# Program-order chaining of TensorE work in the attention phase, with finer interleaving of scores, value projections, transposes and probability-times-value products

A Trainium2 kernel in Tile, reviewed for correctness before it was run.

## The reference

~~~python
import jax, jax.numpy as jnp
from jax import lax
import numpy as np
D_MODEL = 1024
BATCH = 1
SEQ = 512
DEPTH = 2
N_CONV_LAYERS = DEPTH // 2
N_ATTN_LAYERS = DEPTH - N_CONV_LAYERS
CONV_WIDTH = 3
HEAD_DIM = 64
N_HEADS = D_MODEL // HEAD_DIM
BRANCHES = ((128, 1), (512, 4), (2048, 16))
N_BRANCHES = len(BRANCHES)
Q_WIDTH = N_BRANCHES * N_HEADS * HEAD_DIM
D_FF = -(-8 * D_MODEL // (3 * 256)) * 256
ROPE_THETA = 10000.0
RMS_EPS = 1e-6
NEG_INF = -1e30
kernel_name = "yoco_shortconv_dilated_attention_trunk"
def rms_norm(x, g):
    xf = x.astype(jnp.float32)
    y = xf * lax.rsqrt(jnp.mean(xf * xf, axis=-1, keepdims=True) + RMS_EPS)
    return (y * g.astype(jnp.float32)).astype(x.dtype)
def rope(t, positions):
    half = HEAD_DIM // 2
    inv_freq = ROPE_THETA ** (-jnp.arange(half, dtype=jnp.float32) / half)
    ang = positions.astype(jnp.float32)[..., None] * inv_freq
    cos = jnp.cos(ang)[:, :, None, :]
    sin = jnp.sin(ang)[:, :, None, :]
    t1 = t[..., :half].astype(jnp.float32)
    t2 = t[..., half:].astype(jnp.float32)
    out = jnp.concatenate([t1 * cos - t2 * sin, t2 * cos + t1 * sin], axis=-1)
    return out.astype(t.dtype)
def short_conv_mixer(x, w_in, conv_w, w_out):
    b_gate, c_gate, h = jnp.split(x @ w_in, 3, axis=-1)
    u = c_gate * h
    rhs = conv_w[:, None, :].astype(u.dtype)
    conv = lax.conv_general_dilated(
        u, rhs, window_strides=(1,), padding=[(CONV_WIDTH - 1, 0)],
        dimension_numbers=("NWC", "WIO", "NWC"), feature_group_count=u.shape[-1])
    return (b_gate * conv) @ w_out
def swiglu(x, w_gate_up, w_down):
    g, u = jnp.split(x @ w_gate_up, 2, axis=-1)
    return (jax.nn.silu(g) * u) @ w_down
def dilated_branch(q, k, v, window, dilation):
    band = window // dilation
    B, S, H, Dh = q.shape
    chunk = dilation * band
    Sp = -(-S // chunk) * chunk
    nb = Sp // chunk
    pad = ((0, 0), (0, Sp - S), (0, 0), (0, 0))
    def to_blocks(t):
        t = jnp.pad(t, pad).reshape(B, nb, band, dilation, H, Dh)
        return t.transpose(0, 3, 4, 1, 2, 5)
    def with_prev(t):
        prev = jnp.pad(t, ((0, 0), (0, 0), (0, 0), (1, 0), (0, 0), (0, 0)))[:, :, :, :-1]
        return jnp.concatenate([prev, t], axis=4)
    qb = to_blocks(q * (HEAD_DIM ** -0.5))
    kk = with_prev(to_blocks(k))
    vv = with_prev(to_blocks(v))
    s = jnp.einsum("brhnqd,brhnkd->brhnqk", qb, kk).astype(jnp.float32)
    qi = jnp.arange(band)[:, None]
    kj = jnp.arange(2 * band)[None, :]
    dist = qi + band - kj
    in_band = (dist >= 0) & (dist <= band)
    has_prev = (kj >= band)[None] | (jnp.arange(nb)[:, None, None] > 0)
    mask = in_band[None] & has_prev
    s = jnp.where(mask, s, NEG_INF)
    m = jnp.max(s, axis=-1)
    p = jnp.exp(s - m[..., None])
    l = jnp.sum(p, axis=-1)
    o = jnp.einsum("brhnqk,brhnkd->brhnqd", p, vv.astype(jnp.float32)) / l[..., None]
    lse = m + jnp.log(l)
    o = o.transpose(0, 3, 4, 1, 2, 5).reshape(B, Sp, H, Dh)[:, :S]
    lse = lse.transpose(0, 3, 4, 1, 2).reshape(B, Sp, H)[:, :S]
    return o, lse
def dilated_attention_mixer(x, positions, k_sh, v_sh, w_q, w_o):
    B, S, _ = x.shape
    q = (x @ w_q).reshape(B, S, N_BRANCHES * N_HEADS, HEAD_DIM)
    q = rope(q, positions).reshape(B, S, N_BRANCHES, N_HEADS, HEAD_DIM)
    outs, lses = [], []
    for g, (window, dilation) in enumerate(BRANCHES):
        o, lse = dilated_branch(q[:, :, g], k_sh[:, :, g], v_sh[:, :, g], window, dilation)
        outs.append(o)
        lses.append(lse)
    wts = jax.nn.softmax(jnp.stack(lses, axis=0), axis=0)
    o = jnp.einsum("gbsh,gbshd->bshd", wts, jnp.stack(outs, axis=0))
    return o.astype(x.dtype).reshape(B, S, N_HEADS * HEAD_DIM) @ w_o
def shared_kv(h, positions, kv_norm, w_kv):
    B, S, _ = h.shape
    kv = (rms_norm(h, kv_norm) @ w_kv).reshape(B, S, 2, N_BRANCHES * N_HEADS, HEAD_DIM)
    k = rope(kv[:, :, 0], positions).reshape(B, S, N_BRANCHES, N_HEADS, HEAD_DIM)
    v = kv[:, :, 1].reshape(B, S, N_BRANCHES, N_HEADS, HEAD_DIM)
    return k, v
def setup_inputs(seed: int = 0) -> dict:
    key = jax.random.key(seed)
    ks = jax.random.split(key, 20)
    f32 = jnp.float32
    def w(k, shape, fan_in):
        return jax.random.normal(k, shape, f32) * (fan_in ** -0.5)
    def gain(k, shape):
        return 1.0 + 0.05 * jax.random.normal(k, shape, f32)
    x = jax.random.normal(ks[0], (BATCH, SEQ, D_MODEL), f32)
    offset = jax.random.randint(ks[1], (BATCH, 1), 0, 4096, dtype=jnp.int32)
    positions = offset + jnp.arange(SEQ, dtype=jnp.int32)[None, :]
    nA, nB = N_CONV_LAYERS, N_ATTN_LAYERS
    return {
        "x": x,
        "positions": positions,
        "mix_norm_pre": gain(ks[2], (DEPTH, D_MODEL)),
        "mix_norm_post": gain(ks[3], (DEPTH, D_MODEL)),
        "ffn_norm_pre": gain(ks[4], (DEPTH, D_MODEL)),
        "ffn_norm_post": gain(ks[5], (DEPTH, D_MODEL)),
        "ffn_w_gate_up": w(ks[6], (DEPTH, D_MODEL, 2 * D_FF), D_MODEL),
        "ffn_w_down": w(ks[7], (DEPTH, D_FF, D_MODEL), D_FF),
        "conv_w_in": w(ks[8], (nA, D_MODEL, 3 * D_MODEL), D_MODEL),
        "conv_w": w(ks[9], (nA, CONV_WIDTH, D_MODEL), CONV_WIDTH),
        "conv_w_out": w(ks[10], (nA, D_MODEL, D_MODEL), D_MODEL),
        "kv_norm": gain(ks[11], (D_MODEL,)),
        "w_kv": w(ks[12], (D_MODEL, 2 * Q_WIDTH), D_MODEL),
        "w_q": w(ks[13], (nB, D_MODEL, Q_WIDTH), D_MODEL),
        "w_o": w(ks[14], (nB, N_HEADS * HEAD_DIM, D_MODEL), N_HEADS * HEAD_DIM),
    }
def reference(x, positions, mix_norm_pre, mix_norm_post, ffn_norm_pre, ffn_norm_post,
              ffn_w_gate_up, ffn_w_down, conv_w_in, conv_w, conv_w_out,
              kv_norm, w_kv, w_q, w_o):
    h = x
    for layer in range(DEPTH):
        if layer == N_CONV_LAYERS:
            k_sh, v_sh = shared_kv(h, positions, kv_norm, w_kv)
        hn = rms_norm(h, mix_norm_pre[layer])
        if layer < N_CONV_LAYERS:
            y = short_conv_mixer(hn, conv_w_in[layer], conv_w[layer], conv_w_out[layer])
        else:
            j = layer - N_CONV_LAYERS
            y = dilated_attention_mixer(hn, positions, k_sh, v_sh, w_q[j], w_o[j])
        h = h + rms_norm(y, mix_norm_post[layer])
        f = swiglu(rms_norm(h, ffn_norm_pre[layer]), ffn_w_gate_up[layer], ffn_w_down[layer])
        h = h + rms_norm(f, ffn_norm_post[layer])
    return h
_drawn_inputs = setup_inputs
def setup_inputs(seed=0):
    import zlib
    import numpy as np
    out = dict(_drawn_inputs(seed))
    spreads = {}
    factors = {}
    for name, (base, spread) in spreads.items():
        noise = np.random.default_rng([zlib.crc32(name.encode()), seed]).standard_normal(out[name].shape)
        drawn = base * np.exp(spread * noise) if base else spread * noise
        out[name] = __import__('jax').numpy.asarray(drawn.astype(out[name].dtype))
    for name, factor in factors.items():
        out[name] = (out[name] * factor).astype(out[name].dtype)
    return out
~~~

## The kernel before

This version passed the check below.

~~~python
from contextlib import ExitStack, contextmanager, nullcontext
import concourse.bass as bass
import concourse.tile as tile
from concourse import mybir
from concourse._compat import with_exitstack
F32 = mybir.dt.float32
F32R = mybir.dt.float32r
BF16 = mybir.dt.bfloat16
I32 = mybir.dt.int32
U32 = mybir.dt.uint32
AF = mybir.ActivationFunctionType
ALU = mybir.AluOpType
P = 128
T = 512
NT = T // P
D = 1024
KT = D // P
DFF = 2816
NF = DFF // P
HD = 64
NH = 16
NB = 3
QW = NB * NH * HD
NG = 4
EPS = 1e-6
LINE = 256
MAGIC = 12582912.0
RS = (27.0 / 1024.0) ** (1.0 / 15.0)
PI_IN = 3.1415925
TWO_PI = (6.28125, 0.0019350051879882812, 3.0199159819573507e-07)
@with_exitstack
def trunk(
    ctx: ExitStack,
    tc: tile.TileContext,
    x: bass.AP,
    positions: bass.AP,
    mix_norm_pre: bass.AP,
    mix_norm_post: bass.AP,
    ffn_norm_pre: bass.AP,
    ffn_norm_post: bass.AP,
    ffn_w_gate_up: bass.AP,
    ffn_w_down: bass.AP,
    conv_w_in: bass.AP,
    conv_w: bass.AP,
    conv_w_out: bass.AP,
    kv_norm: bass.AP,
    w_kv: bass.AP,
    w_q: bass.AP,
    w_o: bass.AP,
    consts: bass.AP,
    out: bass.AP,
):
    nc = tc.nc
    PSUM = bass.MemoryType.PSUM
    keep = ctx.enter_context(tc.tile_pool(name="keep", bufs=1))
    wp = ctx.enter_context(tc.tile_pool(name="wp", bufs=2))
    dram = ctx.enter_context(tc.tile_pool(name="dram", bufs=2, space=bass.MemoryType.DRAM))
    psum = ctx.enter_context(tc.tile_pool(name="psum", bufs=4, space=PSUM))
    xp = [keep.tile([P, KT * T], F32R, name=n, align_bytes=LINE) for n in ("xh", "xl")]
    xh, xl = (t.rearrange("p (t k n) -> p t k n", t=NT, n=P) for t in xp)
    zh, zl = (t.rearrange("p (k r j) -> p k r j", k=KT, r=4) for t in xp)
    TJ = P // 4
    h = keep.tile([P, NT, D], F32, name="h")
    ident = keep.tile([P, P], F32, name="ident")
    cst = keep.tile([P, 576], F32, name="cst")
    invf, sgn = cst[:, 0:1], cst[:, 1:2]
    maskA, maskB = cst[:, 2:258], cst[:, 258:514]
    cos = keep.tile([P, T], F32, name="cos")
    sin = keep.tile([P, T], F32, name="sin")
    cols = keep.tile([P, 64], F32, name="cols")
    taps, gq, gkv = cols[:, 0:24], cols[:, 24:32], cols[:, 32:40]
    mhalf = keep.tile([P, 1], F32, name="mhalf")
    nc.vector.memset(mhalf, -0.5)
    def bank(tag, name):
        return psum.tile([P, T], F32, tag=tag, name=name)
    def split(hi, lo, src):
        return [nc.scalar.copy(hi, src).ins,
                nc.vector.tensor_tensor(lo, src, hi.bitcast(F32), ALU.subtract).ins]
    latest = []
    def load(src, a, b):
        raw = wp.tile([P, a, b], F32, tag="raw", name="raw")
        latest[:] = [nc.sync.dma_start(raw, src).ins]
        return raw
    def parts(src, gain=None, pool=wp, bufs=6):
        _, a, b = src.shape
        wh = pool.tile([P, a, b], F32R, tag="wh", name="wh", bufs=bufs, align_bytes=LINE)
        wl = pool.tile([P, a, b], F32R, tag="wl", name="wl", bufs=bufs, align_bytes=LINE)
        if gain is not None:
            for i in range(0, a, a // 2):
                ks = slice(i, i + a // 2)
                g = gain[:, ks].rearrange("p (a x) -> p a x", x=1)
                nc.vector.tensor_tensor(
                    src[:, ks], src[:, ks], g.broadcast_to([P, a // 2, b]), ALU.mult)
        split(wh, wl, src)
        return wh, wl
    def load_cols(w, c0):
        return load(w[:, c0:c0 + 256].rearrange("(k p) n -> p k n", p=P), KT, 256)
    def feature_mm(jobs, t0, t1, attn):
        outs = []
        for ps, _ in jobs:
            if attn:
                ps = ps.rearrange("p (r j) -> p r j", r=4)[:, :, t0 * TJ:t1 * TJ]
            else:
                ps = ps[:, t0 * P:t1 * P].rearrange("p (t n) -> p t n", n=P)
            outs.append(ps)
        x = [z[:, :, :, t0 * TJ:t1 * TJ] for z in (zh, zl)] if attn else [
            z[:, t0:t1].rearrange("p t k n -> p k t n") for z in (xh, xl)]
        todo = [(k, p) for k in range(KT) for p in range(3)]
        if t1 - t0 < NT:
            todo.sort(key=lambda kp: kp[1])
        for i, (k, p) in enumerate(todo):
            for ps, (_, (wh, wl)) in zip(outs, jobs):
                nc.tensor.matmul(ps, (wh, wl, wh)[p][:, k, :], x[p == 2][:, k],
                                 start=i == 0, stop=i == len(todo) - 1)
    @contextmanager
    def behind(marks):
        with ExitStack() as stack:
            for m in marks:
                stack.enter_context(tc.issue_after(m))
            yield
    def feature_mms(makers, between=None, attn=False, marks=((),) * 4):
        half = NT // 2
        if between is None:
            pairs = [m() for m in makers]
            for i in range(0, len(pairs), 2):
                feature_mm(pairs[i:i + 2], 0, NT, attn)
            return [ps for ps, _ in pairs]
        pairs = []
        for i in range(len(makers)):
            if i % 2 == 0:
                for m, mark in zip(makers[i:i + 2], marks[i:i + 2]):
                    with behind(mark):
                        pairs.append(m())
            feature_mm([pairs[i]], 0, half, attn)
            for f in between[i]:
                f()
        for i in range(0, len(pairs), 2):
            feature_mm(pairs[i:i + 2], half, NT, attn)
        return [ps for ps, _ in pairs]
    def makers(tag, raw, gain=None):
        return [lambda j=j: (bank(tag, tag + "f"), parts(raw[:, :, j * P:(j + 1) * P], gain))
                for j in range(2)]
    def token_mm(outs, ah, al, wh, wl, first, last):
        for i, o in enumerate(outs):
            nc.tensor.matmul(o, ah, wh[i], start=first, stop=False)
        for i, o in enumerate(outs):
            nc.tensor.matmul(o, ah, wl[i], start=False, stop=False)
        for i, o in enumerate(outs):
            mm = nc.tensor.matmul(o, al, wh[i], start=False, stop=last)
        return mm.ins
    HALF = [slice(0, 512), slice(512, 1024)]
    def square(pool, y, ssq, junk=None):
        if junk is not None:
            return nc.vector.tensor_tensor_reduce(
                junk, y, y, 1.0 / 1024.0, 0.0, ALU.mult, ALU.add, ssq).ins
        junk = pool.tile([P, 512], BF16, tag="junk", name="junk")
        return nc.scalar.activation(
            junk, y, AF.Square, scale=1.0 / 32.0, accum_out=ssq).ins
    def rsqrt_mean(pool, ssq, tag):
        a = pool.tile([P, 1], F32, tag=tag + "a", name="a")
        nc.gpsimd.tensor_scalar(a, ssq[:, 0:1], EPS, ssq[:, 1:2], ALU.add, ALU.add)
        y = pool.tile([P, 1], F32, tag=tag + "y", name="y")
        nc.gpsimd.tensor_tensor(y, a, mhalf, ALU.pow)
        return y
    def row_gain(pool, g):
        t = pool.tile([P, D], F32, tag="grow", name="grow")
        with tc.issue_after(latest[0]):
            nc.sync.dma_start(t, g.partition_broadcast(P))
        return t
    def norm_x(pool, tt, gain, junk=(None, None), marks=None):
        ssq = pool.tile([P, 2], F32, tag="ssx", name="ssx")
        for i, c in enumerate(HALF):
            square(pool, h[:, tt, c], ssq[:, i:i + 1], junk[i])
        hn = pool.tile([P, D], F32, tag="hg", name="hn", bufs=3)
        r = rsqrt_mean(pool, ssq, "x")
        for i, c in enumerate(HALF):
            if gain is None:
                mark = nc.vector.tensor_scalar(hn[:, c], h[:, tt, c], r, None, ALU.mult)
            else:
                g = gain[i] if isinstance(gain, list) else gain[:, c]
                mark = nc.vector.scalar_tensor_tensor(
                    hn[:, c], h[:, tt, c], r, g, ALU.mult, ALU.mult)
        if marks is not None:
            marks[:] = [mark.ins]
        return hn
    def to_x(tt, hn, attn=False):
        for i, c in enumerate(HALF):
            ps = bank(("mm", "at")[i], "tr").rearrange("p (k t) -> p k t", t=P)
            for k in range(4):
                nc.tensor.transpose(ps[:, k, :], hn[:, c][:, k * P:(k + 1) * P], ident)
            ks = slice(4 * i, 4 * i + 4)
            if attn:
                js = slice(tt * TJ, tt * TJ + TJ)
                ps = ps.rearrange("p k (j r) -> p k r j", r=4)
                split(zh[:, ks, :, js], zl[:, ks, :, js], ps)
            else:
                marks = split(xh[:, tt, ks, :], xl[:, tt, ks, :], ps)
        return None if attn else marks
    class Next:
        def __init__(self, pool, ys, gpost, gpre, n=0):
            self.pool, self.ys, self.n = pool, ys, n
            self.gpost, self.gpre = (g if g is None else row_gain(pool, g) for g in (gpost, gpre))
            self.hn, self.ssq, self.yg = {}, {}, {}
            self.marks, self.added, self.normed = {}, {}, {}
        def add(self, tt, n):
            y, c = self.ys[tt][n], HALF[n]
            if n == 0:
                self.ssq[tt] = self.pool.tile([P, 2], F32, tag="ssn", name="ssn")
                self.yg[tt] = self.pool.tile([P, D], F32, tag="hg", name="yg", bufs=3)
            yg = self.yg[tt]
            marks = [square(self.pool, y, self.ssq[tt][:, n:n + 1]),
                     nc.vector.tensor_tensor(yg[:, c], y, self.gpost[:, c], ALU.mult).ins]
            if n == 1:
                self.marks[tt] = marks
                r = rsqrt_mean(self.pool, self.ssq[tt], "n")
                for c in HALF:
                    self.added[tt] = nc.vector.scalar_tensor_tensor(
                        h[:, tt, c], yg[:, c], r, h[:, tt, c], ALU.mult, ALU.add).ins
        def norm(self, tt):
            self.hn[tt] = norm_x(self.pool, tt, self.gpre, marks=self.normed.setdefault(tt, []))
        def x(self, tt):
            to_x(tt, self.hn.pop(tt), self.gpre is None)
        def after_half(self, tt, n):
            self.add(tt, n)
            if n == 1:
                self.norm(tt)
            if tt >= 2 and n == self.n:
                self.x(tt - 2)
        def rest(self):
            return {"between": [[], [lambda: self.x(2)], [], [lambda: self.x(3)]],
                    "marks": [self.marks[0]] * 2 + [[self.added[NT - 1]], self.normed[NT - 1]]}
    ahead = []
    def in_turn():
        return tc.issue_after(ahead[0]) if ahead else nullcontext()
    def down(apool, act, w, held_pool, after):
        nk = len(act)
        ys = [[bank("mm", f"y{tt}a"), bank("at", f"y{tt}b")] for tt in range(NT)]
        tail = 6
        held = []
        after = after(ys)
        def step(k, tt, a, w, ns=(0, 1)):
            ts = slice(tt * P, (tt + 1) * P)
            wh, wl = w
            return token_mm(
                [ys[tt][n] for n in ns], a[0][:, ts], a[1][:, ts],
                [wh[:, 0, HALF[n]] for n in ns], [wl[:, 0, HALF[n]] for n in ns],
                k == 0, k == nk - 1)
        for k in range(nk):
            if k % 2 == 0:
                raw = load(w[k * P:(k + 2) * P, :].rearrange("(j p) n -> p j n", p=P), 2, D)
            if k == nk - tail:
                hp = held_pool()
            if nk - tail <= k < nk - 4:
                pool, wk = hp, parts(raw[:, k % 2:k % 2 + 1, :], None, hp, tail - 4)
            else:
                pool, wk = apool, parts(raw[:, k % 2:k % 2 + 1, :])
            bufs = tail - 4 if pool is not apool else 4
            ah = pool.tile([P, T], F32R, tag="ah", name="ah", bufs=bufs, align_bytes=LINE)
            al = pool.tile([P, T], F32R, tag="al", name="al", bufs=bufs, align_bytes=LINE)
            split(ah, al, act[k])
            if k < nk - tail:
                for tt in range(NT):
                    step(k, tt, (ah, al), wk)
            else:
                held.append((k, (ah, al), wk))
        for tt in range(NT):
            for n in range(2):
                with in_turn():
                    for k, a, wk in held:
                        mark = step(k, tt, a, wk, (n,))
                    ahead[:] = [mark]
                with in_turn():
                    after.after_half(tt, n)
        return after
    def ffn(layer, pending, after):
        w = ffn_w_gate_up[layer]
        with ExitStack() as phase:
            apool = phase.enter_context(tc.tile_pool(name=f"a{layer}", bufs=4))
            act = []
            for n, bufs in ((1, NF - 12), (0, 12)):
                actp = tc.tile_pool(name=f"act{layer}{n}", bufs=1)
                stack = phase.enter_context(ExitStack())
                pool = stack.enter_context(actp)
                act = [pool.tile([P, T], F32, tag=f"act{k}", name="act")
                       for k in range(bufs)] + act
            for c in range(NF // 2):
                rg = load_cols(w, c * 256)
                ru = load_cols(w, DFF + c * 256)
                mg, mu = makers("mm", rg), makers("at", ru)
                ps = feature_mms(
                    [mg[0], mu[0], mg[1], mu[1]], **(pending.rest() if c == 0 else {}))
                for j in range(2):
                    s = apool.tile([P, T], F32, tag="silu", name="s", bufs=2)
                    nc.scalar.activation(s, ps[2 * j], AF.Silu)
                    nc.vector.tensor_tensor(act[2 * c + j], ps[2 * j + 1], s, ALU.mult)
            def held_pool():
                stack.close()
                return stack.enter_context(tc.tile_pool(name=f"held{layer}", bufs=2))
            return down(apool, act, ffn_w_down[layer], held_pool, after)
    def norm_pool(stack, n):
        return stack.enter_context(tc.tile_pool(name=f"norm{n}", bufs=2, side="right"))
    norm0 = ctx.enter_context(ExitStack())
    with ExitStack() as phase:
        npool = norm_pool(norm0, 0)
        apool = phase.enter_context(tc.tile_pool(name="ac", bufs=4))
        cp = phase.enter_context(tc.tile_pool(name="conv", bufs=1))
        act = [cp.tile([P, T], F32, name=f"conv{k}") for k in range(KT)]
        stack = phase.enter_context(ExitStack())
        up = stack.enter_context(tc.tile_pool(name="u", bufs=1))
        us = [up.tile([P, T + 2], F32, name=f"u{k}") for k in range(4)]
        angles = [up.tile([P, T], F32, name=f"angle{k}") for k in range(4)]
        w = conv_w_in[0]
        first = []
        g0 = npool.tile([1, D], F32, tag="grow", name="g0")
        ones = up.tile([1, P], F32, name="ones")
        rows = up.tile([40, P], F32, name="rows")
        nc.vector.memset(ones, 1.0)
        nc.scalar.dma_start(g0, mix_norm_pre[0:1, :])
        nc.scalar.dma_start(ident, consts[:, 0:P])
        for tt in range(NT):
            nc.sync.dma_start(h[:, tt, :], x[0, tt * P:(tt + 1) * P, :])
            if tt == 1:
                raw = wp.tile([P, KT, 256], F32, tag="raw", name="raw")
                for j in range(2):
                    cs = slice(j * P, (j + 1) * P)
                    latest[:] = [nc.sync.dma_start(
                        raw[:, :, cs], w[:, D:][:, cs].rearrange("(k p) n -> p k n", p=P)).ins]
                first.append(raw)
        nc.sync.dma_start(rows[0:24, :], conv_w[0].rearrange("j (c p) -> (j c) p", p=P))
        nc.sync.dma_start(rows[24:32, :], mix_norm_pre[1].rearrange("(c p) -> c p", p=P))
        nc.sync.dma_start(rows[32:40, :], kv_norm.rearrange("(c p) -> c p", p=P))
        zeros = up.tile([P, T], BF16, name="zeros")
        junk = up.tile([P, T], BF16, name="junk")
        nc.vector.memset(zeros, 0.0)
        idle = bank("at", "idle")
        def warm(n):
            for _ in range(n):
                mark = nc.tensor.matmul(idle, zeros[:, 0:P], zeros, start=True, stop=True).ins
            return mark
        with tc.issue_after(warm(4)):
            gain0 = [bank("mm", "g0a"), bank("at", "g0b")]
            for g, c in zip(gain0, HALF):
                mark = nc.tensor.matmul(g, ones, g0[:, c], start=True, stop=True).ins
        with tc.issue_after(mark):
            mark = warm(2)
        hn0 = [norm_x(npool, tt, gain0, (None, junk)) for tt in range(2)]
        with tc.issue_after(mark):
            for tt in range(2):
                marks0 = to_x(tt, hn0[tt])
        def x0(tt):
            with behind(marks0):
                hn = norm_x(npool, tt, gain0)
            to_x(tt, hn)
        for c in range(KT // 2):
            rc = first.pop() if first else load_cols(w, D + c * 256)
            rv = load_cols(w, 2 * D + c * 256)
            *pc, pv0, pv1 = feature_mms(
                makers("mm", rc) + makers("at", rv),
                [[], [lambda: x0(2)], [lambda: x0(3)], []] if c == 0 else None,
                marks=[()] + [marks0] * 3)
            pv = pv0, pv1
            if c == 0:
                ps = bank("mm", "colps")
                nc.tensor.transpose(ps[:, 0:40], rows, ident[0:40, 0:40])
                nc.vector.tensor_copy(cols[:, 0:40], ps[:, 0:40])
                for u in us:
                    nc.vector.memset(u[:, 0:2], 0.0)
            rb = load_cols(w, c * 256)
            pb = feature_mms(makers("at", rb))
            for j in range(2):
                k = 2 * c + j
                u = us[k % 4]
                cs = apool.tile([P, T], F32, tag="silu", name="cs", bufs=2)
                nc.scalar.copy(cs, pc[j])
                nc.vector.tensor_tensor(u[:, 2:T + 2], pv[j], cs, ALU.mult)
                acc = act[k]
                nc.vector.tensor_scalar(acc, u[:, 0:T], taps[:, k:k + 1], None, ALU.mult)
                for s in (1, 2):
                    nc.vector.scalar_tensor_tensor(
                        acc, u[:, s:s + T], taps[:, 8 * s + k:8 * s + k + 1], acc,
                        ALU.mult, ALU.add)
                mark = nc.vector.tensor_tensor(acc, pb[j], acc, ALU.mult)
            if c == 0:
                posi = angles[0].bitcast(I32)
                with tc.issue_after(latest[0]):
                    nc.sync.dma_start(cst[:, 0:514], consts[:, P:])
                    nc.sync.dma_start(posi, positions[0].partition_broadcast(P))
                ang, n, r = angles[1:4]
                with tc.issue_after(mark.ins):
                    nc.vector.tensor_copy(
                        n.rearrange("p (r j) -> p r j", r=4),
                        posi.rearrange("p (j r) -> p r j", r=4))
                    nc.vector.tensor_scalar(ang, n, invf, None, ALU.mult)
                    for dst, turn in ((sin, 0.0), (cos, 0.25)):
                        nc.vector.tensor_scalar(
                            n, ang, 0.15915494309189535, turn, ALU.mult, ALU.add)
                        nc.vector.tensor_scalar(n, n, MAGIC, -MAGIC, ALU.add, ALU.add)
                        nc.vector.scalar_tensor_tensor(r, n, -TWO_PI[0], ang, ALU.mult, ALU.add)
                        nc.vector.scalar_tensor_tensor(r, n, -TWO_PI[1], r, ALU.mult, ALU.add)
                        nc.vector.scalar_tensor_tensor(r, n, -TWO_PI[2], r, ALU.mult, ALU.add)
                        if turn:
                            nc.vector.tensor_scalar(r, r, 1.5707963267948966, None, ALU.add)
                        nc.vector.tensor_scalar(r, r, -PI_IN, PI_IN, ALU.max, ALU.min)
                        nc.scalar.activation(dst, r, AF.Sin)
                    nc.vector.tensor_scalar(sin, sin, sgn, None, ALU.mult)
        stack.close()
        pending = down(
            apool, act, conv_w_out[0],
            lambda: phase.enter_context(tc.tile_pool(name="heldc", bufs=2)),
            lambda ys: Next(npool, ys, mix_norm_post[0], ffn_norm_pre[0]))
    pending = ffn(0, pending, lambda ys: Next(npool, ys, ffn_norm_post[0], None))
    ys = [[None, None] for _ in range(NT)]
    ws = []
    def load_wo(n, *where):
        for c in range(2):
            raw = load(w_o[0][c * 512:(c + 1) * 512, HALF[n]].rearrange(
                "(j p) n -> p j n", p=P), 4, 512)
            for j in range(2):
                ws.append(parts(raw[:, 2 * j:2 * j + 2, :], None, *where))
    def wo_step(k, tt, n):
        wh, wl = ws[4 * n + k // 2]
        return token_mm([ys[tt][n]], xh[:, tt, k, :], xl[:, tt, k, :],
                        [wh[:, k % 2, :]], [wl[:, k % 2, :]], k == 0, k == KT - 1)
    with ExitStack() as inner:
        qkp = inner.enter_context(tc.tile_pool(name="qk", bufs=12))
        tp = inner.enter_context(tc.tile_pool(name="t", bufs=4))
        sp = inner.enter_context(tc.tile_pool(name="s", bufs=1))
        op = inner.enter_context(tc.tile_pool(name="o", bufs=1))
        vp = inner.enter_context(tc.tile_pool(name="v", bufs=1))
        pp = None
        O = op.tile([P, 6, T], F32, name="O")
        def rope(ps, name, g):
            dst = qkp.tile([P, T], F32, tag="qk", name=name)
            sw = tp.tile([P, T], F32, tag="t", name="sw")
            to = "p (b r j) -> p r b j" if g == 0 else "p (r b j) -> p r b j"
            d, w = (z.rearrange(to, r=4, b=NT) for z in (dst, sw))
            y, co, si = (z.rearrange("p (r b j) -> p r b j", r=4, b=NT) for z in (ps, cos, sin))
            for s in range(0, P, 64):
                nc.scalar.copy(w[s:s + 32], y[s + 32:s + 64])
                nc.scalar.copy(w[s + 32:s + 64], y[s:s + 32])
            nc.vector.tensor_tensor(d, y, co, ALU.mult)
            nc.vector.tensor_tensor(w, w, si, ALU.mult)
            nc.vector.tensor_tensor(dst, dst, sw, ALU.add)
            return dst
        def rope_mms(g, i, rest, fill):
            c0 = g * NH * HD + i * 256
            d = []
            ms = []
            for src, gain in ((w_q[0], gq), (w_kv, gkv)):
                tag = "at" if ms and rest else "mm"
                ms += makers(tag, load_cols(src, c0), gain)
                if not rest:
                    d += [rope(ps, f"qk{g}", g) for ps in feature_mms(ms[-2:], None, True)]
                    fill()
            if rest:
                d = [rope(ps, f"qk{g}", g) for ps in feature_mms(ms, attn=True, **rest)]
            return d[0:2], d[2:4]
        def cols0(b):
            return (0, 128) if b == 0 else (256 * b - 128, 256)
        class Heads:
            def __init__(self, i, qk):
                self.i, self.qk = i, qk
                self.pt = [pp.tile([P, 4, (896, 1024)[part]], F32, tag=f"p{part}", name=f"p{part}")
                           for part in range(2)]
                self.st = [sp.tile([P, NT, 4, 2], F32, tag=f"st{part}", name=f"st{part}")
                           for part in range(2)]
                self.vs, self.fs, self.flight, self.o = [], [], [], {}
            def p(self, part, hh, b):
                lo, n = cols0(b) if part == 0 else (256 * b, 256)
                return self.pt[part][:, hh, lo:lo + n]
            def scores(self, part, pr, b2):
                st = self.st[part]
                ps = [bank("at", "s").rearrange("p (b k) -> p b k", b=2) for _ in range(2)]
                for b in (b2, b2 + 1):
                    for e in range(2):
                        if part == 0 and b + e == 0:
                            continue
                        q, k = self.qk[e + 1 if part else 0]
                        kb = b if part else b - 1 + e
                        for h2 in range(2):
                            rw = slice(64 * h2, 64 * h2 + 64)
                            nc.tensor.matmul(
                                ps[h2][:, b - b2, e * P:(e + 1) * P],
                                q[pr][rw, b * P:(b + 1) * P], k[pr][rw, kb * P:(kb + 1) * P],
                                start=True, stop=True)
                    lo = 128 if part == 0 and b == 0 else 0
                    mask = (maskA, maskB)[part]
                    for h2 in range(2):
                        hh = 2 * pr + h2
                        nc.vector.tensor_tensor_reduce(
                            self.p(part, hh, b), ps[h2][:, b - b2, lo:], mask[:, lo:],
                            1.0, -3.0e38, ALU.add, ALU.max, st[:, b, hh, 0:1])
                if b2 == 0:
                    return
                for hh in (2 * pr, 2 * pr + 1):
                    nm = sp.tile([P, NT], F32, tag="nm", name="nm", bufs=4)
                    nc.vector.tensor_scalar(nm, st[:, :, hh, 0], -0.125, None, ALU.mult)
                    for b in range(NT):
                        p = self.p(part, hh, b)
                        nc.scalar.activation(p, p, AF.Exp, bias=nm[:, b:b + 1], scale=0.125,
                                             accum_out=st[:, b, hh, 1:2])
            def factors(self):
                other = []
                flat = [st.rearrange("p b h x -> p b (h x)") for st in self.st]
                ots = [sp.tile([P, NT, 4, 2], F32, tag=f"ot{n}", name=f"ot{n}") for n in range(2)]
                oflat = [o.rearrange("p b h x -> p b (h x)") for o in ots]
                bounce = [dram.tile([T, 8], F32, tag=f"d{n}", name=f"d{n}") for n in range(2)]
                tiles = [d.rearrange("(r b j) x -> r j b x", r=4, b=NT) for d in bounce]
                rows = [d.rearrange("(r p) x -> p r x", p=P) for d in bounce]
                for r in range(4):
                    nc.gpsimd.dma_start(tiles[0][r], flat[0][r * TJ:(r + 1) * TJ])
                nc.gpsimd.dma_start(rows[1], flat[1])
                for r in range(4):
                    nc.gpsimd.dma_start(oflat[0][r * TJ:(r + 1) * TJ], tiles[1][r])
                nc.gpsimd.dma_start(oflat[1], rows[0])
                for part in range(2):
                    a, b = self.st[part], ots[part]
                    ma, la, mb, lb = a[:, :, :, 0], a[:, :, :, 1], b[:, :, :, 0], b[:, :, :, 1]
                    mx = sp.tile([P, NT, 4], F32, tag="mx", name="mx", bufs=2)
                    ea = sp.tile([P, NT, 4], F32, tag="ea", name="ea", bufs=2)
                    eb = sp.tile([P, NT, 4], F32, tag="eb", name="eb", bufs=2)
                    f = sp.tile([P, NT, 4], F32, tag=f"f{part}", name=f"f{part}", bufs=2)
                    nc.vector.tensor_tensor(mx, ma, mb, ALU.max)
                    nc.vector.tensor_tensor(ea, ma, mx, ALU.subtract)
                    nc.vector.tensor_tensor(eb, mb, mx, ALU.subtract)
                    nc.scalar.activation(ea, ea, AF.Exp, scale=0.125)
                    nc.scalar.activation(eb, eb, AF.Exp, scale=0.125)
                    nc.vector.tensor_tensor(f, ea, la, ALU.mult)
                    nc.vector.tensor_tensor(eb, eb, lb, ALU.mult)
                    nc.vector.tensor_tensor(f, f, eb, ALU.add)
                    nc.vector.reciprocal(f, f)
                    nc.vector.tensor_tensor(f, f, ea, ALU.mult)
                    self.fs.append(f)
            def values(self, g):
                raw = load_cols(w_kv, QW + g * NH * HD + self.i * 256)
                w = [parts(raw[:, 4 * j:4 * j + 4, :], gkv[:, 4 * j:4 * j + 4]) for j in range(2)]
                v = vp.tile([P, NT, 256], F32, tag=f"v{g}", name=f"v{g}")
                self.vs.append(v)
                ps = [bank("mm", "vps").rearrange("p (b k) -> p b k", b=2) for _ in range(2)]
                def piece(n):
                    for k in range(KT):
                        wh, wl = (x[:, k % 4, :] for x in w[k // 4])
                        for p in range(3):
                            for m in range(2):
                                nc.tensor.matmul(
                                    ps[m][:, n, :], (zh, zh, zl)[p][:, k, 2 * m + n],
                                    (wh, wl, wh)[p],
                                    start=k == 0 and p == 0, stop=k == KT - 1 and p == 2)
                    if n:
                        for m in range(2):
                            rs = slice(2 * m, 2 * m + 2)
                            if g:
                                nc.scalar.copy(v[:, rs, :], ps[m])
                                continue
                            for r in (2 * m, 2 * m + 1):
                                for b in range(NT):
                                    nc.scalar.copy(
                                        v[r * TJ:(r + 1) * TJ, b, :],
                                        ps[m][b * TJ:(b + 1) * TJ, r - 2 * m, :])
                return [lambda: piece(0), lambda: piece(1)]
            def transposed(self, pr, part, hh, b2):
                trf = bank("at", "tr")
                tr = trf.rearrange("p (b k) -> p b k", b=2)
                trs = tp.tile([P, 2, 256], F32, tag="t", name="trs")
                lo0 = 128 if part == 0 and b2 == 0 else 0
                for b in (b2, b2 + 1):
                    lo = 128 if part == 0 and b == 0 else 0
                    p = self.p(part, hh, b)
                    nc.vector.tensor_scalar(
                        p, p, self.fs[part][:, b, hh:hh + 1], None, ALU.mult)
                    for e in range(lo, 256, P):
                        nc.tensor.transpose(
                            tr[:, b - b2, e:e + P], p[:, e - lo:e - lo + P], ident)
                nc.scalar.copy(trs.rearrange("p a b -> p (a b)")[:, lo0:], trf[:, lo0:])
                return trs
            def times_v(self, pr, part, b2, trs):
                new = pr not in self.o
                if new:
                    self.o[pr] = bank("at", "o")
                o = self.o[pr]
                mark = None
                for b in (b2, b2 + 1):
                    for e in range(2):
                        if part == 0 and b + e == 0:
                            continue
                        for hh in range(2):
                            orow = slice(64 * hh, 64 * hh + 64)
                            vcol = slice(128 * pr + 64 * hh, 128 * pr + 64 * hh + 64)
                            v = self.vs[1 + e][:, b, vcol] if part else self.vs[0][:, b - 1 + e, vcol]
                            out = o[orow].rearrange("p (r j) -> p r j", r=4)
                            rhs = trs[hh][:, b - b2, e * P:(e + 1) * P]
                            if part == 0:
                                out = out[:, :, b * TJ:(b + 1) * TJ]
                                rhs = rhs.rearrange("p (r j) -> p r j", r=4)
                            else:
                                out = out[:, b]
                            first = new and b == 0 and e == 0
                            with tc.issue_after(mark) if mark else nullcontext():
                                m = nc.tensor.matmul(
                                    out, v, rhs, start=first, stop=part == 0 and e == 1,
                                    skip_group_check=True).ins
                            if first:
                                mark = m
                if part == 1 or b2 == 0:
                    return
                k = 2 * self.i + pr
                if k < 6:
                    nc.scalar.copy(O[:, k, :], o)
                else:
                    heads_x(k, o)
            def units(self):
                def unit(pr, part, b2):
                    self.flight.append(((pr, part, b2), [
                        self.transposed(pr, part, hh, b2) for hh in (2 * pr, 2 * pr + 1)]))
                    if len(self.flight) > 1:
                        self.rest()
                return [lambda a=(pr, part, b2): unit(*a)
                        for pr in range(2) for part in (1, 0) for b2 in (0, 2)] + [self.rest]
            def rest(self):
                what, trs = self.flight.pop(0)
                self.times_v(*what, trs)
        def heads_x(k, o):
            split(xh[:, :, k, :].rearrange("p t (j r) -> p t j r", r=4),
                  xl[:, :, k, :].rearrange("p t (j r) -> p t j r", r=4),
                  o.rearrange("p (r t j) -> p t j r", r=4, t=NT))
        todo = []
        def fill():
            for f in todo[:2]:
                f()
            del todo[:2]
        for i in range(NG):
            qk = [rope_mms(g, i, pending.rest() if i == 0 and g == 0 else {}, fill)
                  for g in range(NB)]
            for f in todo:
                f()
            if pp is None:
                norm0.close()
                pp = inner.enter_context(tc.tile_pool(name="p", bufs=1))
            heads = Heads(i, qk)
            todo = [lambda a=(part, pr, b2): heads.scores(*a)
                    for part in range(2) for pr in range(2) for b2 in (0, 2)]
            for g in range(NB):
                for piece in heads.values(g):
                    piece()
                    fill()
            heads.factors()
            todo = heads.units()
        load_wo(0)
        for k in range(6):
            heads_x(k, O[:, k, :])
        for tt in range(NT):
            ys[tt][0] = bank("mm", f"y{tt}")
        steps = [(k, tt) for k in range(6) for tt in range(NT)]
        for n, f in enumerate(todo):
            for s in steps[3 * n:3 * n + 3]:
                wo_step(*s, 0)
            f()
    with ExitStack() as phase:
        npool = norm_pool(phase, 1)
        wo = phase.enter_context(ExitStack())
        wop = wo.enter_context(tc.tile_pool(name="wo", bufs=4))
        pending = Next(npool, ys, mix_norm_post[1], ffn_norm_pre[1], 1)
        load_wo(1, wop, 4)
        for tt in range(NT):
            ys[tt][1] = bank("at", f"y{tt}")
        tail = 7, 0
        for n in range(2):
            for k in range((6, 0)[n], tail[n]):
                for tt in range(NT):
                    wo_step(k, tt, n)
        for tt in range(NT):
            for n in range(2):
                with in_turn():
                    for k in range(tail[n], KT):
                        mark = wo_step(k, tt, n)
                    ahead[:] = [mark]
                with in_turn():
                    pending.after_half(tt, n)
        wo.close()
        class Last(Next):
            def after_half(self, tt, n):
                self.add(tt, n)
                if n == 1:
                    for q, c in zip((nc.sync, nc.scalar if tt == NT - 1 else nc.sync), HALF):
                        q.dma_start(out[0, tt * P:(tt + 1) * P, c], h[:, tt, c])
        ffn(1, pending, lambda ys: Last(npool, ys, ffn_norm_post[1], None))
_INS = ["x", "positions", "mix_norm_pre", "mix_norm_post", "ffn_norm_pre", "ffn_norm_post",
        "ffn_w_gate_up", "ffn_w_down", "conv_w_in", "conv_w", "conv_w_out", "kv_norm",
        "w_kv", "w_q", "w_o"]
def _consts():
    import numpy as np
    neg = np.float32(-1e30)
    p = np.arange(P)
    c = np.zeros((P, 130 + 512), np.float32)
    c[:, 0:128] = np.eye(P, dtype=np.float32)
    half = HD // 2
    c[:, 128] = (10000.0 ** (-(np.arange(half, dtype=np.float32)) / np.float32(half))).astype(np.float32)[p % half]
    c[:, 129] = np.where(p % HD < half, -1.0, 1.0)
    q, k = p[:, None], p[None, :]
    tq, tk = (4 * (z % 32) + z // 32 for z in (q, k))
    c[:, 130:258] = np.where(tk >= tq, 0, neg)
    c[:, 258:386] = np.where(tk <= tq, 0, neg)
    c[:, 386:514] = np.where(k <= q, 0, neg)
    c[:, 514:642] = np.where((k <= q) & (k % 4 == q % 4), 0, neg)
    return c
def kernel(**inputs):
    import numpy as np
    import concourse.bacc as bacc
    from concourse.bass_utils import run_bass_kernel_spmd
    nc = bacc.Bacc("TRN2", target_bir_lowering=False, num_devices=1)
    arrays, args = {}, []
    given = {n: np.ascontiguousarray(inputs[n]) for n in _INS}
    given["consts"] = _consts()
    for name, a in given.items():
        arrays[f"in_{name}"] = a
        args.append(nc.dram_tensor(f"in_{name}", a.shape, mybir.dt.from_np(a.dtype), kind="ExternalInput").ap())
    args.append(nc.dram_tensor("out_0", (1, T, D), F32, kind="ExternalOutput").ap())
    with tile.TileContext(nc, schedule_with_timeline_sim=True) as tc:
        trunk(tc, *args)
    r = run_bass_kernel_spmd(nc, [arrays], core_ids=[0])
    return r.results[0]["out_0"]
~~~

## The change

The change fixes the TensorE issue order in the attention phase. A helper, `strict`, makes each matmul or transpose issue after the previously chained one, so the scheduler keeps the hand-written interleaving. Score work now covers four blocks per call over four PSUM banks. One queued unit is placed in the middle of each q or k projection and one after it, and the value products run two units behind the transposes. The arithmetic is meant to stay the same.

~~~diff
--- before.py
+++ after.py
@@ -94,9 +94,13 @@
         split(wh, wl, src)
         return wh, wl
     def load_cols(w, c0):
         return load(w[:, c0:c0 + 256].rearrange("(k p) n -> p k n", p=P), KT, 256)
-    def feature_mm(jobs, t0, t1, attn):
+    traced = []
+    def strict(op, *args, **kwargs):
+        with tc.issue_after(traced[0]) if traced else nullcontext():
+            traced[:] = [op(*args, **kwargs).ins]
+    def feature_mm(jobs, t0, t1, attn, fill=None):
         outs = []
         for ps, _ in jobs:
             if attn:
                 ps = ps.rearrange("p (r j) -> p r j", r=4)[:, :, t0 * TJ:t1 * TJ]
@@ -108,23 +112,29 @@
         todo = [(k, p) for k in range(KT) for p in range(3)]
         if t1 - t0 < NT:
             todo.sort(key=lambda kp: kp[1])
         for i, (k, p) in enumerate(todo):
+            if fill and i == len(todo) // 2:
+                fill()
             for ps, (_, (wh, wl)) in zip(outs, jobs):
-                nc.tensor.matmul(ps, (wh, wl, wh)[p][:, k, :], x[p == 2][:, k],
-                                 start=i == 0, stop=i == len(todo) - 1)
+                args = ps, (wh, wl, wh)[p][:, k, :], x[p == 2][:, k]
+                kwargs = {"start": i == 0, "stop": i == len(todo) - 1}
+                if fill:
+                    strict(nc.tensor.matmul, *args, **kwargs)
+                else:
+                    nc.tensor.matmul(*args, **kwargs)
     @contextmanager
     def behind(marks):
         with ExitStack() as stack:
             for m in marks:
                 stack.enter_context(tc.issue_after(m))
             yield
-    def feature_mms(makers, between=None, attn=False, marks=((),) * 4):
+    def feature_mms(makers, between=None, attn=False, marks=((),) * 4, fill=None):
         half = NT // 2
         if between is None:
             pairs = [m() for m in makers]
             for i in range(0, len(pairs), 2):
-                feature_mm(pairs[i:i + 2], 0, NT, attn)
+                feature_mm(pairs[i:i + 2], 0, NT, attn, fill)
             return [ps for ps, _ in pairs]
         pairs = []
         for i in range(len(makers)):
             if i % 2 == 0:
@@ -139,9 +149,15 @@
         return [ps for ps, _ in pairs]
     def makers(tag, raw, gain=None):
         return [lambda j=j: (bank(tag, tag + "f"), parts(raw[:, :, j * P:(j + 1) * P], gain))
                 for j in range(2)]
-    def token_mm(outs, ah, al, wh, wl, first, last):
+    def token_mm(outs, ah, al, wh, wl, first, last, strictly=False):
+        if strictly:
+            for i, o in enumerate(outs):
+                strict(nc.tensor.matmul, o, ah, wh[i], start=first, stop=False)
+                strict(nc.tensor.matmul, o, ah, wl[i], start=False, stop=False)
+                strict(nc.tensor.matmul, o, al, wh[i], start=False, stop=last)
+            return
         for i, o in enumerate(outs):
             nc.tensor.matmul(o, ah, wh[i], start=first, stop=False)
         for i, o in enumerate(outs):
             nc.tensor.matmul(o, ah, wl[i], start=False, stop=False)
@@ -416,12 +432,12 @@
             raw = load(w_o[0][c * 512:(c + 1) * 512, HALF[n]].rearrange(
                 "(j p) n -> p j n", p=P), 4, 512)
             for j in range(2):
                 ws.append(parts(raw[:, 2 * j:2 * j + 2, :], None, *where))
-    def wo_step(k, tt, n):
+    def wo_step(k, tt, n, strictly=False):
         wh, wl = ws[4 * n + k // 2]
-        return token_mm([ys[tt][n]], xh[:, tt, k, :], xl[:, tt, k, :],
-                        [wh[:, k % 2, :]], [wl[:, k % 2, :]], k == 0, k == KT - 1)
+        return token_mm([ys[tt][n]], xh[:, tt, k, :], xl[:, tt, k, :], [wh[:, k % 2, :]],
+                        [wl[:, k % 2, :]], k == 0, k == KT - 1, strictly)
     with ExitStack() as inner:
         qkp = inner.enter_context(tc.tile_pool(name="qk", bufs=12))
         tp = inner.enter_context(tc.tile_pool(name="t", bufs=4))
         sp = inner.enter_context(tc.tile_pool(name="s", bufs=1))
@@ -449,9 +465,10 @@
             for src, gain in ((w_q[0], gq), (w_kv, gkv)):
                 tag = "at" if ms and rest else "mm"
                 ms += makers(tag, load_cols(src, c0), gain)
                 if not rest:
-                    d += [rope(ps, f"qk{g}", g) for ps in feature_mms(ms[-2:], None, True)]
+                    d += [rope(ps, f"qk{g}", g) for ps in feature_mms(
+                        ms[-2:], None, True, fill=fill)]
                     fill()
             if rest:
                 d = [rope(ps, f"qk{g}", g) for ps in feature_mms(ms, attn=True, **rest)]
             return d[0:2], d[2:4]
@@ -467,32 +484,32 @@
                 self.vs, self.fs, self.flight, self.o = [], [], [], {}
             def p(self, part, hh, b):
                 lo, n = cols0(b) if part == 0 else (256 * b, 256)
                 return self.pt[part][:, hh, lo:lo + n]
-            def scores(self, part, pr, b2):
+            def scores(self, part, pr):
                 st = self.st[part]
-                ps = [bank("at", "s").rearrange("p (b k) -> p b k", b=2) for _ in range(2)]
-                for b in (b2, b2 + 1):
+                banks = [[bank("at", "s").rearrange("p (b k) -> p b k", b=2) for _ in range(2)]
+                         for _ in range(2)]
+                for b in range(NT):
                     for e in range(2):
                         if part == 0 and b + e == 0:
                             continue
                         q, k = self.qk[e + 1 if part else 0]
                         kb = b if part else b - 1 + e
                         for h2 in range(2):
                             rw = slice(64 * h2, 64 * h2 + 64)
-                            nc.tensor.matmul(
-                                ps[h2][:, b - b2, e * P:(e + 1) * P],
-                                q[pr][rw, b * P:(b + 1) * P], k[pr][rw, kb * P:(kb + 1) * P],
-                                start=True, stop=True)
+                            strict(nc.tensor.matmul,
+                                   banks[b // 2][h2][:, b % 2, e * P:(e + 1) * P],
+                                   q[pr][rw, b * P:(b + 1) * P], k[pr][rw, kb * P:(kb + 1) * P],
+                                   start=True, stop=True)
+                for b in range(NT):
                     lo = 128 if part == 0 and b == 0 else 0
                     mask = (maskA, maskB)[part]
                     for h2 in range(2):
                         hh = 2 * pr + h2
                         nc.vector.tensor_tensor_reduce(
-                            self.p(part, hh, b), ps[h2][:, b - b2, lo:], mask[:, lo:],
+                            self.p(part, hh, b), banks[b // 2][h2][:, b % 2, lo:], mask[:, lo:],
                             1.0, -3.0e38, ALU.add, ALU.max, st[:, b, hh, 0:1])
-                if b2 == 0:
-                    return
                 for hh in (2 * pr, 2 * pr + 1):
                     nm = sp.tile([P, NT], F32, tag="nm", name="nm", bufs=4)
                     nc.vector.tensor_scalar(nm, st[:, :, hh, 0], -0.125, None, ALU.mult)
                     for b in range(NT):
@@ -541,12 +558,12 @@
                     for k in range(KT):
                         wh, wl = (x[:, k % 4, :] for x in w[k // 4])
                         for p in range(3):
                             for m in range(2):
-                                nc.tensor.matmul(
-                                    ps[m][:, n, :], (zh, zh, zl)[p][:, k, 2 * m + n],
-                                    (wh, wl, wh)[p],
-                                    start=k == 0 and p == 0, stop=k == KT - 1 and p == 2)
+                                strict(nc.tensor.matmul,
+                                       ps[m][:, n, :], (zh, zh, zl)[p][:, k, 2 * m + n],
+                                       (wh, wl, wh)[p],
+                                       start=k == 0 and p == 0, stop=k == KT - 1 and p == 2)
                     if n:
                         for m in range(2):
                             rs = slice(2 * m, 2 * m + 2)
                             if g:
@@ -568,18 +585,17 @@
                     p = self.p(part, hh, b)
                     nc.vector.tensor_scalar(
                         p, p, self.fs[part][:, b, hh:hh + 1], None, ALU.mult)
                     for e in range(lo, 256, P):
-                        nc.tensor.transpose(
-                            tr[:, b - b2, e:e + P], p[:, e - lo:e - lo + P], ident)
+                        strict(nc.tensor.transpose,
+                               tr[:, b - b2, e:e + P], p[:, e - lo:e - lo + P], ident)
                 nc.scalar.copy(trs.rearrange("p a b -> p (a b)")[:, lo0:], trf[:, lo0:])
                 return trs
             def times_v(self, pr, part, b2, trs):
                 new = pr not in self.o
                 if new:
                     self.o[pr] = bank("at", "o")
                 o = self.o[pr]
-                mark = None
                 for b in (b2, b2 + 1):
                     for e in range(2):
                         if part == 0 and b + e == 0:
                             continue
@@ -594,67 +610,65 @@
                                 rhs = rhs.rearrange("p (r j) -> p r j", r=4)
                             else:
                                 out = out[:, b]
                             first = new and b == 0 and e == 0
-                            with tc.issue_after(mark) if mark else nullcontext():
-                                m = nc.tensor.matmul(
-                                    out, v, rhs, start=first, stop=part == 0 and e == 1,
-                                    skip_group_check=True).ins
-                            if first:
-                                mark = m
+                            strict(nc.tensor.matmul, out, v, rhs, start=first,
+                                   stop=part == 0 and e == 1, skip_group_check=True)
                 if part == 1 or b2 == 0:
                     return
                 k = 2 * self.i + pr
                 if k < 6:
                     nc.scalar.copy(O[:, k, :], o)
                 else:
                     heads_x(k, o)
             def units(self):
-                def unit(pr, part, b2):
-                    self.flight.append(((pr, part, b2), [
-                        self.transposed(pr, part, hh, b2) for hh in (2 * pr, 2 * pr + 1)]))
-                    if len(self.flight) > 1:
+                def unit(n, what):
+                    if n % 2 == 0:
                         self.rest()
-                return [lambda a=(pr, part, b2): unit(*a)
-                        for pr in range(2) for part in (1, 0) for b2 in (0, 2)] + [self.rest]
+                    if what:
+                        pr, part, b2 = what
+                        self.flight.append((what, [
+                            self.transposed(pr, part, hh, b2) for hh in (2 * pr, 2 * pr + 1)]))
+                whats = [(pr, part, b2) for pr in range(2) for part in (1, 0) for b2 in (0, 2)]
+                return [lambda a=a: unit(*a) for a in enumerate(whats + [None])]
             def rest(self):
-                what, trs = self.flight.pop(0)
-                self.times_v(*what, trs)
+                for what, trs in self.flight:
+                    self.times_v(*what, trs)
+                self.flight.clear()
         def heads_x(k, o):
             split(xh[:, :, k, :].rearrange("p t (j r) -> p t j r", r=4),
                   xl[:, :, k, :].rearrange("p t (j r) -> p t j r", r=4),
                   o.rearrange("p (r t j) -> p t j r", r=4, t=NT))
         todo = []
         def fill():
-            for f in todo[:2]:
-                f()
-            del todo[:2]
+            if todo:
+                todo.pop(0)()
         for i in range(NG):
             qk = [rope_mms(g, i, pending.rest() if i == 0 and g == 0 else {}, fill)
                   for g in range(NB)]
-            for f in todo:
-                f()
+            while todo:
+                fill()
             if pp is None:
                 norm0.close()
                 pp = inner.enter_context(tc.tile_pool(name="p", bufs=1))
             heads = Heads(i, qk)
-            todo = [lambda a=(part, pr, b2): heads.scores(*a)
-                    for part in range(2) for pr in range(2) for b2 in (0, 2)]
+            todo += [lambda a=(part, pr): heads.scores(*a)
+                     for part in range(2) for pr in range(2)]
             for g in range(NB):
                 for piece in heads.values(g):
+                    fill()
                     piece()
-                    fill()
             heads.factors()
-            todo = heads.units()
+            todo += [lambda: None] * (3 if i < NG - 1 else 0) + heads.units()
         load_wo(0)
         for k in range(6):
             heads_x(k, O[:, k, :])
         for tt in range(NT):
             ys[tt][0] = bank("mm", f"y{tt}")
         steps = [(k, tt) for k in range(6) for tt in range(NT)]
-        for n, f in enumerate(todo):
+        for n, f in enumerate(list(todo)):
             for s in steps[3 * n:3 * n + 3]:
-                wo_step(*s, 0)
+                wo_step(*s, 0, True)
             f()
     with ExitStack() as phase:
         npool = norm_pool(phase, 1)
         wo = phase.enter_context(ExitStack())
~~~

## The check

The check is the build for the chip, then a run in the instruction-level simulator with its race detector on. The run must end, and the outputs must be finite and agree with the reference within bounds. The ways it can end:

A. it passes
B. a data race: two accesses to the same memory (SBUF, PSUM or DRAM) that nothing orders, a PSUM bank conflict among them
C. a semaphore race: a wait that different increments can meet, or an increment or clear that is not ordered with a wait and can change what the wait sees
D. deadlock or hang: instructions wait on each other for ever, whether the build finds the cycle, the simulator stops, or the run times out
E. NaN or inf turns up in an output or on the way
F. wrong values: finite, but they differ from the reference by more than the check allows
G. a read of memory that was never written or still holds another tile's data, or an access out of bounds
H. the build refuses the kernel: no space, an operand or instruction that the hardware rules do not allow, or a check of the builder such as low-precision accumulation
I. the chip stops the program with an error

## The review, before the run

The main risk is a cycle between the fixed TensorE order and tile slots. Data dependencies and the `strict` chain both follow program order. A cycle therefore needs a slot whose release comes later in the program than the instruction that waits for it.

**Queue counts.** For i = 1..3, `rope_mms` calls `fill` four times per g, twelve in all. The queue holds three `lambda: None` plus nine units, also twelve. Scores queue four calls against six `fill()` calls in the values loop, so all scores are traced before `heads.factors()`. In the last loop, nine units with three steps each cover the 24 `wo_step` calls.

**Units.** `unit` calls `rest` on even n. Calls 2, 4, 6 and 8 consume units (0,1), (2,3), (4,5) and (6,7). Entry 8 has `what` None and only drains. Nothing is lost or repeated.

**Tag "t", four slots, least trusted.** `trs` and the rope's `sw` share it. Units 0 and 1 hold all four slots when the rope of g=1 q asks for two. Their readers, `times_v` of units 0 and 1, are traced after that rope, inside unit 2. The old code kept only one unit in flight here.
- Those TensorE products need `trs` tiles already written, an "at" bank for `o`, and `self.vs`. None of these depends on the waiting rope.
- The products can be scheduled first. They free the four slots, the two `sw` take two, and unit 2's `trs` take the other two.
- Unit 3's `trs` wait for that rope, whose projection is already complete on TensorE.
- The pattern repeats for g=1 k (units 2, 3), g=2 q (units 4, 5) and g=2 k (units 6, 7), where unit 8 drains. No cycle appears.

**Tag "at", four banks.**
- `scores` now takes all four. Earlier holders are released by ACT or DVE instructions traced earlier. The next scores call waits only for the previous call's `tensor_tensor_reduce`.
- During units, `o` plus two units of `tr` would want five banks. Unit 3's second `tr` waits for the copy of unit 2's first, and that copy's `trs` slot is reachable as shown above.

**Tag "mm", four banks.** Two projection pairs alternate. g=2 q waits for the g=1 q rope, which waits only for products that precede g=2 q on TensorE. A fill inside `feature_mm` uses only "at", so the open accumulation banks are untouched. At the end, four `ys` banks follow the values copies.

**PSUM accumulation flags.** The Trainium skill's PSUM page says `first_mm` clears written-bits for a bank and the quadrants written. In `times_v`, both hh starts come at b=0, e=0 on separate row halves, and the chain replaces the removed `mark` ordering. Projection groups left open across a fill are in other banks. `values` starts its second column half only after the first has finished.

**Scores banks.** Each bank sees one h2, so one row tile only. For part 0, b=0, the unwritten first 128 columns are skipped by `lo`. All matmuls precede the reductions in the trace, and Tile orders the same-bank accesses.

**Other reuse.** The `qk` (12), `p0`/`p1`, `st`, `v0`–`v2` and `wh`/`wl` tiles all have their last readers earlier in program order than the next first write. `heads_x` overwrites the shared x tiles only after the last values pieces.

**Build and names.** `feature_mm`'s local `todo` does not shadow the list that `fill` closes over. `todo +=` keeps the outer binding. `strict` needs `.ins` from `nc.tensor.transpose`, which the old code never read; this is a small unproved point. `token_mm` returns None in strict mode, and its callers there ignore the result. Tile sizes and pool depths are unchanged.

**Numerics.** Each accumulation keeps its operands and order, so values should match the previous version.

Chances: A 86%, B 2%, C 1%, D 6%, E 1%, F 1%, G 1%, H 2%, I 0%.

Forecast: A

## The result

The version passed the check. It also gave the right result on a Trainium2 chip.

## Why

**Tag "t", four slots.** Here a tile waits for a release that is traced later. From i = 1 on, the three `lambda: None` and nine units match the twelve fills of `rope_mms`. So unit 0 falls after the g=0 k projection, unit 1 in the middle of the g=1 q projection, and unit 2 after that projection.

Units 0 and 1 fill all four slots with `trs`. Next in code order come the two `sw` of the g=1 q rope, which wait. The readers that release the slots, `times_v` of units 0 and 1, are traced after that rope, in unit 2.

It holds because those products need nothing from the rope. They need `trs` already copied, `self.vs`, and a bank for `o`. On TensorE they are chained behind the transposes of units 0 and 1 and the g=1 q matmuls. Those matmuls need "mm" banks released by earlier ropes and weight tiles whose slots earlier matmuls release. The scheduler can issue them while `sw` waits. The later trips have the same shape: units 2 and 3 before the g=1 k rope, 4 and 5 before g=2 q, 6 and 7 before g=2 k.

**Tag "at", four banks.** `o` is first written after the `tr` tiles of only two units, so it can take the bank freed by unit 0's first copy. That copy already has its `trs` slot. Unit 3's second `tr` later waits for unit 2's first copy, whose slot comes from products earlier on TensorE.

The lag matters here. Suppose `if n % 2 == 0:` became `n % 4 == 0` (not run). In code order, unit 2's first copy comes before the first write of `o`, and the four `tr` tiles of units 2 and 3 would hold all four banks. That copy would wait for a "t" slot held by units 0 and 1. Only `times_v` releases those slots, and `times_v` would wait for a bank for `o` that this copy has to free. That is a cycle.

**Tag "mm", four banks.** g=2 q needs the banks that the g=1 q rope reads. That rope waits for products chained before g=2 q, so the order is consistent. The fill at `i == len(todo) // 2` writes only "at" banks, so the open projection groups keep their banks and written-bits.

**Start flags in `times_v`.** The old code ordered later products of the same call behind the start with `mark`. Now `strict(nc.tensor.matmul, out, v, rhs, start=first,` chains every product. Products on other columns of `o` write none of the start's bytes, but they share its tile and bank, where Tile gives two TensorE instructions queue order. Without any order, one issued early could have its bits cleared, and the next add would overwrite its sum.

**Scores before factors.** Four score calls are queued, and the values loop calls `fill()` six times before `heads.factors()`. The twelve fills of `rope_mms` have emptied the old units before that. With more than six score calls queued, `factors` would be traced before some `st` was written.

**Same sums.** With one output per call, the strict branch of `token_mm` issues the same three products in the same order as before. `feature_mm`, `values` and `times_v` keep their operand order too.

**Not settled.** The pass shows that the build found no slot deadlock and the detector reported no race. It does not show the actual schedule, how close it came to a cycle, or whether the change made the kernel faster. No variant with a part left out was run.

## On a chip

The check counts a PSUM bank conflict that nothing orders as a data race, and none was reported. On a chip, the Trainium skill's PSUM page says, two engines meeting in one bank and quadrant end the run with status 1004. Here the chip result was reported right; how many runs that covers, and at what speed, is not shown.

## The review in hindsight

The forecast was right. The deciding step was on tag "t": the review saw that the readers that free the slots are "traced after that rope, inside unit 2", and then listed what those products need, concluding "None of these depends on the waiting rope." Counting fills against queued units is what placed unit 1 before that rope and unit 2 after it, so the argument rests on the real interleaving.

The bank argument was also sound: five banks wanted against four, settled by naming the copy that unit 3's second `tr` waits for.

Two points were thinner. The line on "Other reuse" asserts program order for many tags without counting each. The review also did not work out how large a lag the four slots and four banks would bear. The doubt about `.ins` on `nc.tensor.transpose` was fairly marked, and the run closed it.

## What to carry to other kernels

When a change chains one engine's instructions in program order, look for each tile whose first write waits for a slot that an instruction traced later releases. For each, list everything the releasing instruction needs, slots and banks of other tags and the instructions chained before it included, and check that none of it comes from the waiter or from what waits on it. When matmuls share a PSUM bank and only the first carries the start flag, check that something still puts that one first after an ordering mark is removed.
